# A change to a kernel

A Trainium2 kernel in Tile. Each change is traced through the code before it is run; then its result is given, and at the end why.

## The inputs

From the reference program:

~~~python
D_MODEL = 1024
BATCH = 1
SEQ = 1024
DEPTH = 1
DEC_BATCH = 8
DEC_SEQ = 16
PAST_LEN = 2048
CHUNK = 64
HEAD_DIM = 64
H_A = 8
H_B = 8
W_A = H_A * HEAD_DIM
W_B = H_B * HEAD_DIM
BAND_CHUNKS = 8
BAND_PAST = BAND_CHUNKS * CHUNK
BAND_LEN = BAND_PAST + CHUNK
MAX_REL = 128
Q_BLOCK = 128
PLE_DIM = 256
PEER_HEADS = 8
PEER_DK = 128
N_KEYS = 128
N_EXPERTS = N_KEYS * N_KEYS
PEER_TOPK = 16
PEER_TOKEN_BLOCK = 256
RMS_EPS = 1e-6
FORGET_BIAS_INIT = 3.0
IN_W = 3 * W_A + H_A + 3 * W_B + 2 * D_MODEL
IN_SPLITS = [int(s) for s in np.cumsum([W_A, W_A, W_A, H_A, W_B, W_B, W_B, D_MODEL])]
kernel_name = "fox_chunkband_peer_streaming_encoder"
~~~

## The kernel

This version passes the check below. Parts that the changes do not touch are left out, as marked.

~~~python
import math
from contextlib import ExitStack
import concourse.bass as bass
import concourse.tile as tile
from concourse import mybir
from concourse.masks import make_identity
F32 = mybir.dt.float32
F32R = mybir.dt.float32r
BF = mybir.dt.bfloat16
I32 = mybir.dt.int32
U32 = mybir.dt.uint32
AF = mybir.ActivationFunctionType
OP = mybir.AluOpType
AX = mybir.AxisListType
PSUM = bass.MemoryType.PSUM
P = 128
D = 1024
NT = 9
TS = 8
BIG = 1.0e30
EPS = 1e-6
GROUPS = ([8, 0, 1, 2], [3, 4, 5, 6, 7])
DENSE = (3, 4, 5, 6, 7)
PRE = tuple(range(3, 128, 4)) + tuple(range(1, 128, 32))
KC = 15
NP = 4
SM = 6
PB = (2, 2)
SETUP = -1500
SC = 3
NH = (6, 5)
RING = 4
GD = 2
SR = 2
UNITS = (4, 0, 1, 5, 2, 6, 3, 7)
LOW = -1000000
# ... lines 37 to 39 left out
FILL = -300000
MID = (-500000, 0)
def build(tc, I, O, dbg=None, stop=None):
    nc = tc.nc
    top = ExitStack()
    def pool(stack, name, bufs=1, **kw):
        return stack.enter_context(tc.tile_pool(name=name, bufs=bufs, reuse_waits="tile", **kw))
    const = pool(top, "const")
# ... lines 48 to 50 left out
    def psum(stack, nb, ns, w):
        nonlocal psb, psz, pss
        psb = pool(stack, f"psb{w}", nb, space=PSUM)
        psz = pool(stack, f"psz{w}", 2, space=PSUM)
        pss = pool(stack, f"pss{w}", ns, space=PSUM)
        wide[0] = w
    def sbank(name):
        return pss.tile([P, wide[0]], F32, tag="s2", name=name)
    small = pool(top, "small", SM)
    gat = steps = None
    def bank(name, w=512):
        return psb.tile([P, 512], F32, tag="b1", name=name)
    def zbank(name):
        return psz.tile([P, 512], F32, tag="z", name=name)
    def evac(out, in_):
        nc.scalar.copy(out, in_)
    ident = const.tile([P, P], F32, name="ident")
    make_identity(nc, ident)
    ident_b = const.tile([P, P], BF, name="ident_b")
    nc.vector.tensor_copy(ident_b, ident)
    half = const.tile([P, 8], F32, name="half")
    nc.vector.memset(half, -0.5)
    m_diag = const.tile([P, P], BF, name="m_diag")
    m_corner = const.tile([P, 64], BF, name="m_corner")
    nc.vector.memset(m_corner[0:64, :], 0.0)
    nc.vector.memset(m_corner[64:128, :], BIG)
    m_new = [const.tile([P, P], BF, name=f"m_new{s}") for s in range(2)]
    m_blk = [const.tile([P, P], BF, name=f"m_blk{s}") for s in range(2)]
    sel_p = const.tile([P, 8, P], F32R, name="sel_p")
    qn = const.tile([P, 2], F32, name="qn")
    kn = const.tile([P, 2, P], F32, name="kn")
    bfv = const.tile([P, 8], F32, name="bfv")
    rb0 = const.tile([P, 8], F32, name="rb0")
    def const_loads():
        nc.sync.dma_start(qn, I["qn"])
        nc.vector.tensor_scalar(qn, qn, -0.125, None, op0=OP.mult)
        nc.sync.dma_start(kn, I["kn"].rearrange("(o a) c -> o a c", o=1).broadcast_to([P, 2, P]))
        nc.sync.dma_start(bfv, I["b_f"].rearrange("(o a) -> o a", o=1).broadcast_to([P, 8]))
        nc.sync.dma_start(rb0, I["rb0"].rearrange("(o a) -> o a", o=1).broadcast_to([P, 8]))
    lf_d = dram.tile([8, P], F32, name="lf_d")
    kT_d = dram.tile([8, P, 1024], F32, name="kT_d")
    v_d = dram.tile([8, P, 8, P], F32, name="v_d")
# ... lines 93 to 96 left out
    def wpools(stack, name, w, ns, nh):
        nonlocal wst, whl
        wmax[0] = w
        wst = pool(stack, f"wst{name}", ns)
        whl = pool(stack, f"whl{name}", nh)
    carry = act.tile([40, 1], F32, name="carry")
    cP = act.tile([P, 1024], F32R, name="cP")
    ones = act.tile([P, 1], F32, name="ones")
    nc.vector.memset(ones, 1.0)
    def setup_masks(dec):
        sel_s = dec.tile([P, 8, P], F32R, name="sel_s", bufs=1)
        def tmp(name):
            return dec.tile([P, 512], F32, tag="kc", name=name, bufs=KC)
        zero = tmp("zero")[:, 0:P]
        nc.vector.memset(zero, 0.0)
        one = tmp("one")
        nc.vector.memset(one, 1.0)
        def keep(out, in_, pattern, fill, base, cm):
            nc.gpsimd.affine_select(out, in_, pattern=pattern, compare_op=OP.is_ge, fill=fill,
                                    base=base, channel_multiplier=cm)
# ... lines 117 to 121 left out
        for s in range(2):
            mk = tmp(f"mk{s}")
            a, b_, c, d_ = (mk[:, P * k:P * k + P] for k in range(4))
            a3, b3, c3, d3 = (x.rearrange("p (b j) -> p b j", j=16) for x in (a, b_, c, d_))
            keep(b3, z3, [[-32, 8], [0, 16]], BIG, 128 * s, 1)
            keep(b3, b3, [[32, 8], [0, 16]], BIG, 31 - 128 * s, -1)
            nc.vector.tensor_copy(m_blk[s], b_)
            keep(a3, b3, [[-32, 8], [-1, 16]], BIG, 128 * s, 1)
            keep(c3, z3, [[-32, 8], [-1, 16]], BIG, 128 * s - 16, 1)
            keep(d3, z3, [[32, 8], [0, 16]], BIG, 15 - 128 * s, -1)
            nc.vector.tensor_tensor(c, c, d_, op=OP.min)
            nc.vector.tensor_tensor(a, a, c, op=OP.max)
            nc.vector.tensor_copy(m_new[s], a)
        for q in range(2):
            t1 = tmp(f"t1{q}").rearrange("p (h c) -> p h c", h=4)
            t2 = tmp(f"t2{q}").rearrange("p (h c) -> p h c", h=4)
            o3 = one.rearrange("p (h c) -> p h c", h=4)
            for t, off in ((t1, 4 * q), (t2, 32 + 4 * q)):
                keep(t, o3, [[-1, 4], [0, P]], 0.0, -off, 1)
                keep(t, t, [[1, 4], [0, P]], 0.0, off, -1)
            nc.vector.tensor_tensor(sel_p[:, 4 * q:4 * q + 4, :], t1, t2, op=OP.add)
        for q in range(2):
            t1 = tmp(f"t1{q}s").rearrange("p (h c) -> p h c", h=4)
            t2 = tmp(f"t2{q}s").rearrange("p (h c) -> p h c", h=4)
            for t, off in ((t1, 0), (t2, 64)):
                for u in range(2):
                    for s in range(2):
                        v = t[:, 2 * u + s, :].rearrange("p (b h i) -> p b h i", b=4, h=2)
                        o4 = one[:, 0:P].rearrange("p (b h i) -> p b h i", b=4, h=2)
                        base = off + 32 * s + 2 * (2 * q + u)
                        keep(v, o4, [[-8, 4], [-1, 2], [0, 16]], 0.0, -base, 1)
                        keep(v, v, [[8, 4], [1, 2], [0, 16]], 0.0, base, -1)
            nc.vector.tensor_tensor(sel_s[:, 4 * q:4 * q + 4, :], t1, t2, op=OP.add)
        return sel_s
    def wload(src, nk, w, name, extra=None, eng=None):
        out = []
        tot = w + (8 if extra is not None else 0)
        for k0 in range(0, nk, 2):
            n = min(2, nk - k0)
            st = wst.tile([P, 2, wmax[0]], F32, tag="st", name=f"{name}s{k0}")
            nc.sync.dma_start(st[:, 0:n, 0:w], src[:, k0:k0 + n, :])
            if extra is not None:
                nc.sync.dma_start(st[:, 0:n, w:tot], extra[:, k0:k0 + n, :])
            hi = whl.tile([P, 2, wmax[0]], F32R, tag="hi", name=f"{name}h{k0}")
            lo = whl.tile([P, 2, wmax[0]], F32R, tag="lo", name=f"{name}l{k0}")
            nc.scalar.copy(hi[:, 0:n, 0:tot], st[:, 0:n, 0:tot])
            (eng or lo_eng).tensor_tensor(lo[:, 0:n, 0:tot], st[:, 0:n, 0:tot], hi[:, 0:n, 0:tot].bitcast(F32), op=OP.subtract)
            for j in range(n):
                out.append((hi[:, j, 0:tot], lo[:, j, 0:tot]))
        return out
    def mm3(out, lh, ll, ws, a=0, b=None, first=True, last=True):
        nk = len(ws)
        for k, (wh, wl) in enumerate(ws):
            nc.tensor.matmul(out, lh[:, k, :], wh[:, a:b], start=first and k == 0, stop=False)
            nc.tensor.matmul(out, lh[:, k, :], wl[:, a:b], start=False, stop=False)
            nc.tensor.matmul(out, ll[:, k, :], wh[:, a:b], start=False, stop=last and k == nk - 1)
    def rstd_of(ss, n, w, name):
        r = small.tile([P, 8], F32, tag="rstd", name=f"{name}r")
        nc.vector.tensor_scalar(r[:, 0:w], ss, 1.0 / n, EPS, op0=OP.mult, op1=OP.add)
        nc.gpsimd.tensor_tensor(r[:, 0:w], r[:, 0:w], half[:, 0:w], op=OP.pow)
        return r[:, 0:w]
# ... lines 183 to 197 left out
    def norm_phase(g, tiles, aT):
# ... lines 199 to 201 left out
        for t in tiles:
            xs.append(row.tile([P, D], F32, tag="x", name=f"x{t}", bufs=len(tiles) if g == 0 else 2))
            nc.sync.dma_start(xs[-1], I["x"][t * P:(t + 1) * P, :])
            if len(xs) == 1:
                gm = row.tile([P, D], F32, name=f"gm{g}", bufs=1)
# ... lines 207 to 209 left out
        for n, t in enumerate(tiles):
            x = xs[n]
            sq = row.tile([P, D], F32, tag="sq", name=f"sq{t}")
            ss = small.tile([P, 8], F32, tag="ss", name=f"ss{t}")
# ... lines 214 to 218 left out
    def attention_phase(g, tiles, aT, yT):
        st = ExitStack()
        nts = len(tiles)
        aTh, aTl = aT
        npr = max([t + 1 for t in tiles if t != TS] + [0])
        slot = {t: t for t in range(npr)}
        slot[TS] = npr
        WK = npr * P
        pmax[0] = WK
        wpools(st, f"u{g}", 392, 2, NH[g])
        at = pool(st, f"at{g}", 2)
        dec = pool(st, f"dec{g}", 2) if TS in tiles else None
# ... lines 231 to 233 left out
        fl = at.tile([P, nts, 8], F32, name=f"fl{g}", bufs=1)
        pending = []
        def load_unit(u):
            br = u // 4
            ws = wload(I["wu"][u], 8, 384, f"wu{g}{u}", extra=I["wfl"] if u == UNITS[0] else None,
                       eng=nc.vector if (u == UNITS[0]) == (g == 0) else None) if g == 0 else wload(I["wu"][u], 8, 384, f"wu{g}{u}", extra=I["wfl"] if u == UNITS[0] else None, eng=nc.gpsimd if u in UNITS[0:NP] else None)
            kT = at.tile([P, WK], F32, tag="kT", name=f"kT{g}{u}")
            vU = at.tile([P, npr + (TS in tiles), P], F32, tag="vU", name=f"vU{g}{u}")
            hi = min(x for x in tiles if x != TS)
            if hi > 0:
                lo = 0 if br == 0 else max(0, hi - 4)
                if lo < hi:
                    nc.sync.dma_start(kT[:, lo * P:hi * P], kT_d[u, :, lo * P:hi * P])
                    nc.sync.dma_start(vU[:, lo:hi, :], v_d[u, :, lo:hi, :])
            Dn = None
            if br == 1:
                Dn = at.tile([P, 2, 256], F32, tag="Dn", name=f"Dn{g}{u}")
                nc.sync.dma_start(Dn, I["biasP"][u - 4])
                for h in range(2):
                    hh = 2 * (u - 4) + h
                    nc.vector.tensor_scalar(Dn[:, h, :], Dn[:, h, :], rb0[:, hh:hh + 1], -1.0,
                                            op0=OP.subtract, op1=OP.mult)
                    nc.vector.memset(Dn[0:64, h, 192:256], BIG)
            return ws, kT, vU, Dn
        def project(u, n, t, ws, kT, vU, Dn):
            br = u // 4
# ... lines 260 to 263 left out
            if u == UNITS[0]:
                nc.vector.tensor_tensor(fl[:, n, :], z[:, 384:392], bfv, op=OP.add)
            kq = at.tile([P, 256], F32, tag="kq", name=f"kq{nm}", bufs=3 if g == 0 else 2)
            ss = small.tile([P, 8], F32, tag="ss", name=f"ssz{nm}")
            for h in range(4):
                nc.scalar.activation(kq[:, 64 * h:64 * h + 64], z[:, 64 * h:64 * h + 64], AF.Square, accum_out=ss[:, h:h + 1])
            r = rstd_of(ss[:, 0:4], 64, 4, f"kq{nm}")
            nc.vector.tensor_tensor(kq.rearrange("p (h c) -> p h c", h=4), z[:, 0:256].rearrange("p (h c) -> p h c", h=4),
                                    r.unsqueeze(2).broadcast_to([P, 4, 64]), op=OP.mult)
            nc.vector.tensor_tensor(kq[:, 0:P], kq[:, 0:P], kn[:, br, :], op=OP.mult)
            vt = vU[:, slot[t], :]
            nc.scalar.copy(vt, z[:, 256:384])
            if br == 0:
                rows = slice(t * P, (t + 1) * P)
                ko, vo, cu = O["kA"], O["vA"], u
            elif t >= 4:
                rows = slice((t - 4) * P, (t - 3) * P)
                ko, vo, cu = O["kB"], O["vB"], u - 4
            else:
                ko = None
            if ko is not None:
                nc.sync.dma_start(ko[rows, cu * P:(cu + 1) * P], kq[:, 0:P])
                nc.sync.dma_start(vo[rows, cu * P:(cu + 1) * P], vt)
            tp = bank(f"tp{nm}")
            nc.tensor.transpose(tp[:, 0:P], kq[:, 0:P], ident)
            nc.tensor.transpose(tp[:, P:2 * P], kq[:, P:2 * P], ident)
            qp = at.tile([P, 2, P], F32, tag="qp", name=f"qp{nm}", bufs=2 * nts if g == 0 else nts + 1)
            nc.gpsimd.memset(qp, 0.0)
            if t == TS:
                kTs = at.tile([P, P], F32, tag="kTs", name=f"kTs{nm}")
                nc.scalar.copy(kTs, tp[:, 0:P])
                q4 = qp.rearrange("p a c -> p (a c)").rearrange("p (b h i) -> p b h i", b=8, h=2)
                for h in range(2):
                    s = slice(64 * h, 64 * h + 64)
                    nc.scalar.activation(q4[s, :, h, :], tp[s, P:2 * P].rearrange("p (b i) -> p b i", i=16),
                                         AF.Copy, scale=qn[s, br:br + 1])
                pending.append(decode(u, br, qp, kTs, vU[:, slot[TS], :], n, at, dec, yT))
            else:
                nc.scalar.copy(kT[:, t * P:(t + 1) * P], tp[:, 0:P])
                for h in range(2):
                    s = slice(64 * h, 64 * h + 64)
                    nc.scalar.activation(qp[s, h, :], tp[s, P:2 * P], AF.Copy, scale=qn[s, br:br + 1])
                if g < len(GROUPS) - 1:
                    nc.sync.dma_start(kT_d[u, :, t * P:(t + 1) * P], kT[:, t * P:(t + 1) * P])
                    nc.sync.dma_start(v_d[u, :, t, :], vt)
                pending.append([lambda: prompt(g, u, br, t, n, qp, kT, vU, Dn, at, yT)])
        def order(p):
            if TS not in tiles:
                return p
            d = p[tiles.index(TS)]
            r = [x for i, x in enumerate(p) if i != tiles.index(TS)]
            out = [[d[0]], [r[0][0], d[1]], [r[1][0], d[2]], [r[2][0], d[3]]]
            return out
        last = []
        for u in UNITS:
            unit = load_unit(u)
            pending.clear()
            for n, t in enumerate(tiles):
                project(u, n, t, *unit)
                if u != UNITS[0]:
# ... lines 324 to 332 left out
    def logf(g, tiles, fl, at, dec):
# ... lines 334 to 336 left out
        l = [at.tile([P, 40], F32, name=f"lg{g}{i}", bufs=1) for i in range(6)]
# ... lines 338 to 351 left out
        l40 = at.tile([P, n, 40], F32, name=f"l40{g}", bufs=1)
        nc.vector.memset(l40, 0.0)
        t3 = t_.rearrange("p (n h) -> p n h", h=8)
        w3 = w_.rearrange("p (n h) -> p n h", h=8)
        nc.vector.tensor_tensor(l40[:, :, 0:8], w3, t3, op=OP.subtract)
        nc.vector.tensor_copy(l40[:, :, 32:40], l40[:, :, 0:8])
        lT = at.tile([P, pmax[0] // P, P], F32, tag="pT", name=f"lT{g}", bufs=PB[pmax[0] > 512]) if pmax[0] // P >= n else None
        lT = at.tile([P, n, P], F32, name=f"lT{g}", bufs=1) if lT is None else lT
        lT = lT[0:40, 0:n, :]
        for i, t in enumerate(tiles):
            ps = bank(f"lt{g}{t}")
            nc.tensor.transpose(ps[0:40, 0:P], l40[:, i, :], ident)
            nc.scalar.copy(lT[:, i, :], ps[0:40, 0:P])
        for i, t in enumerate(tiles):
            nc.sync.dma_start(O["lf"][:, t * P:(t + 1) * P], lT[0:8, i, :])
        pt = [t for t in tiles if t != TS]
        if pt:
            i0 = tiles.index(pt[0])
            c0, c1 = pt[0] * P, (pt[-1] + 1) * P
            if c0 == 0:
                nc.vector.memset(cP.bitcast(F32), 0.0)
            c32 = at.tile([P, pmax[0]], F32, tag="p", name=f"c32{g}", bufs=PB[pmax[0] > 512])[0:40, 0:c1 - c0]
            nc.vector.tensor_tensor_scan(c32, ones[0:40, :].broadcast_to([40, c1 - c0]),
                                         lT[:, i0:i0 + len(pt), :].rearrange("p n c -> p (n c)"),
                                         0.0 if c0 == 0 else carry, op0=OP.mult, op1=OP.add)
            if g == 0:
                nc.vector.tensor_copy(carry, c32[:, c1 - c0 - 1:c1 - c0])
            nc.scalar.copy(cP[0:40, c0:c1], c32)
            nc.vector.tensor_tensor(cP[32:40, c0:c1], c32[32:40, :], cP[32:40, c0:c1].bitcast(F32), op=OP.subtract)
        if TS in tiles:
            i = tiles.index(TS)
            nc.sync.dma_start(lf_d, lT[0:8, i, :])
            cs = dec.tile([P, 2176], F32, tag="N", name="cs")
# ... lines 385 to 388 left out
            cS = dec.tile([P, 2064], F32R, name="cS", bufs=1)
# ... lines 390 to 393 left out
    def softmax_rows(N, n, nmin, at, name):
        p = at.tile([P, pmax[0]], F32, tag="p", name=f"p{name}", bufs=PB[pmax[0] > 512])
        sm = small.tile([P, 2], F32, tag="sm", name=f"sm{name}")
        nc.scalar.activation(p[:, 0:n], N, AF.Exp, bias=nmin, scale=-1.0, accum_out=sm[:, 0:1])
        nc.vector.reciprocal(sm[:, 1:2], sm[:, 0:1])
        nc.scalar.mul(p[:, 0:n], p[:, 0:n], sm[:, 1:2])
        return p
    def prompt(g, u, br, t, n, qp, kT, vU, Dn, at, yT):
        nm = f"{g}{u}{t}"
        nk = t + 1 if br == 0 else min(t, 4) + 1
        k0 = t + 1 - nk
        W = nk * P
        po = bank(f"po{nm}")
        both = W <= 512 and wide[0] == 1024
        for h in range(2):
            if h == 0 or not both:
                N2 = sbank(f"N{nm}{h}")
            N = N2[:, 512 * h:512 * h + 512] if both else N2
            for c0 in range(0, W, 512):
                c1 = min(W, c0 + 512)
                last = c1 == W
                rhs = kT[:, k0 * P + c0:k0 * P + c1]
                if br == 0:
                    nc.tensor.matmul(N[:, c0:c1], qp[:, h, :], rhs, start=True, stop=False)
                    nc.tensor.matmul(N[:, c0:c1], sel_p[:, 2 * u + h, :], cP[:, c0:c1], start=False, stop=not last)
                    if last:
                        nc.tensor.matmul(N[:, W - P:W], ident_b, m_diag, start=False, stop=True)
                else:
                    corner = nk == 5 and c0 == 0
                    nc.tensor.matmul(N[:, c0:c1], qp[:, h, :], rhs, start=True, stop=not corner)
                    if corner:
                        nc.tensor.matmul(N[:, 0:64], ident_b, m_corner, start=False, stop=True)
            mn = small.tile([P, 2], F32, tag="mn", name=f"mn{nm}{h}")
            if br == 0:
                nc.vector.tensor_reduce(mn[:, 0:1], N[:, 0:W], axis=AX.X, op=OP.min)
                m = mn[:, 0:1]
            else:
                v = min(256, W)
                if W > v:
                    nc.vector.tensor_reduce(mn[:, 0:1], N[:, 0:W - v], axis=AX.X, op=OP.min)
                nc.vector.tensor_tensor_reduce(N[:, W - v:W], N[:, W - v:W], Dn[:, h, 256 - v:256], 1.0,
                                               mn[:, 0:1] if W > v else 3.0e38, OP.add, OP.min, mn[:, 1:2])
                m = mn[:, 1:2]
            p = softmax_rows(N[:, 0:W], W, m, at, f"{nm}{h}")
            pT = at.tile([P, pmax[0] // P, P], F32, tag="pT", name=f"pT{nm}{h}", bufs=PB[pmax[0] > 512])
            for j0 in range(0, nk, 4):
                j1 = min(nk, j0 + 4)
                ps = bank(f"pt{nm}{h}{j0}")
                for j in range(j0, j1):
                    nc.tensor.transpose(ps[:, (j - j0) * P:(j - j0 + 1) * P], p[:, j * P:(j + 1) * P], ident)
                evac(pT[:, j0:j1, :], ps[:, 0:(j1 - j0) * P].rearrange("p (j c) -> p j c", c=P))
            for j in range(nk):
                nc.tensor.matmul(po[64 * h:64 * h + 64, 0:P], vU[:, k0 + j, 64 * h:64 * h + 64], pT[:, j, :],
                                 start=j == 0, stop=j == nk - 1)
        nc.scalar.copy(yT[:, u, n * P:(n + 1) * P], po[:, 0:P])
    def decode(u, br, qp, kTs, vU, n, at, dec, yT):
        uu = u % 4
        L = 2048 if br == 0 else 512
        nj = L // P
        nk = nj + 1
        W = L + P
        q3 = qp.rearrange("p a c -> p (a c)").rearrange("p (b q) -> p b q", b=8)
        state = {}
        def scores(s):
            nm = f"d{u}{s}"
            N = dec.tile([P, 2176], F32, tag="N", name=f"N{nm}")
            mn = small.tile([P, 8], F32, tag="mnd", name=f"mn{nm}", bufs=2)
            kc = []
            for b4 in range(4):
                b = 4 * s + b4
                if br == 0:
                    parts = []
                    for q in range(4):
                        kt = dec.tile([P, 512], F32, tag="kc", name=f"kc{nm}{b4}{q}", bufs=KC)
                        nc.sync.dma_start(kt, I["kA"][b, uu, :, q * 512:(q + 1) * 512])
                        parts.append(kt)
                else:
                    kt = dec.tile([P, 512], F32, tag="kc", name=f"kc{nm}{b4}", bufs=KC)
                    nc.sync.dma_start(kt, I["kB"][b, uu])
                    parts = [kt]
                kc.append(parts)
            if br == 1:
                bs = dec.tile([P, 528], F32, tag="bs", name=f"bs{nm}", bufs=1)
                for b4 in range(4):
                    nc.sync.dma_start(bs[32 * b4:32 * b4 + 32, :], I["biasS"][2 * uu:2 * uu + 2].rearrange("h i c -> (h i) c"))
            nch = L // 512
            for q in range(nch + 1):
                w = 512 if q < nch else P
                ps = sbank(f"S{nm}{q}")[:, 0:w]
                if br == 0:
                    if q < nch:
                        rc = logf.cS[:, q * 512:(q + 1) * 512]
                    else:
                        rc = logf.cS[:, 2048:2064].unsqueeze(1).broadcast_to([P, 8, 16])
                    nc.tensor.matmul(ps, decode.sel[:, 2 * uu + s, :], rc, start=True, stop=False)
                if q == nch:
                    nc.tensor.matmul(ps, ident_b, (m_new if br == 0 else m_blk)[s], start=br == 1, stop=False)
                for b4 in range(4):
                    rhs = kc[b4][q] if q < nch else kTs
                    nc.tensor.matmul(ps[32 * b4:32 * b4 + 32, :], q3[:, 4 * s + b4, :], rhs,
                                     start=br == 1 and q < nch, stop=True)
                if br == 0:
                    nc.scalar.copy(N[:, q * 512:q * 512 + w], ps)
                    nc.vector.tensor_reduce(mn[:, q:q + 1], ps, axis=AX.X, op=OP.min)
                else:
                    o = N[:, q * 512:q * 512 + w]
                    if q < nch:
                        nc.vector.tensor_tensor(o, ps, bs[:, 0:512], op=OP.subtract)
                    else:
                        nc.vector.tensor_tensor(o.rearrange("p (b j) -> p b j", j=16), ps.rearrange("p (b j) -> p b j", j=16),
                                                bs[:, 512:528].unsqueeze(1).broadcast_to([P, 8, 16]), op=OP.subtract)
                        nc.vector.tensor_reduce(mn[:, 0:1], N[:, 0:W], axis=AX.X, op=OP.min)
            if br == 0:
                nc.vector.tensor_reduce(mn[:, 6:7], mn[:, 0:nch + 1], axis=AX.X, op=OP.min)
            sm = small.tile([P, 2], F32, tag="smd", name=f"sm{nm}", bufs=3)
            nc.scalar.activation(N[:, 0:W], N[:, 0:W], AF.Exp, bias=mn[:, 6:7] if br == 0 else mn[:, 0:1],
                                 scale=-1.0, accum_out=sm[:, 0:1])
            nc.vector.reciprocal(sm[:, 1:2], sm[:, 0:1])
            state[s] = (N, sm)
        def outputs(s):
            nm = f"d{u}{s}"
            N, sm = state[s]
            pT = dec.tile([P, 17, P], F32, tag="pT", name=f"pT{nm}", bufs=1)
# ... lines 517 to 523 left out
            for j0 in range(0, nk, 4):
                vcs = []
                for b4 in range(4):
# ... lines 527 to 529 left out
                    vc = dec.tile([P, 4, P], F32, tag="kc", name=f"vc{nm}{b4}{j0}", bufs=KC)
# ... lines 531 to 537 left out
            ob = dec.tile([P, P], F32, tag="ob", name=f"ob{nm}")
# ... lines 539 to 546 left out
    h1_d = [dram.tile([P, D], F32, name=f"h1_d{t}") for t in range(NT)]
    n2_d = [dram.tile([P, D], F32, name=f"n2_d{t}") for t in range(NT)]
    rt_d = [dram.tile([3, P, P], F32, name=f"rt_d{t}") for t in range(NT)]
    DT = list(DENSE)
    TD = len(DT) * P
    NC = TD // 64
    G_d = dram.tile([NC, P, P, 64], F32, name="G_d")
    h2_d = [dram.tile([P, D], F32, name=f"h2_d{t}") for t in range(NT)]
    ge_d = dram.tile([len(PRE), P, TD], F32, name="ge_d")
    def merge_phase(g, tiles, ym, aT, yT):
        st = ExitStack()
# ... lines 558 to 562 left out
        nts = len(tiles)
        mrow = [mr.tile([P, D], F32, name=f"mr{g}{n}", bufs=1) for n in range(nts)]
        for cg in range(2):
            cs = slice(cg * 512, cg * 512 + 512)
            for br in range(2):
                ws = wload(I["wg"][cg, :, :, br * 512:br * 512 + 512], 8, 512, f"wg{g}{cg}{br}")
                up = mg.tile([P, 4, 512], F32, tag="up", name=f"up{g}{cg}{br}", bufs=2 if g == 0 else 1)
                nc.sync.dma_start(up, I["wup"][cg, :, 4 * br:4 * br + 4, :])
                for n, t in enumerate(tiles):
# ... lines 572 to 574 left out
                    tg = mg.tile([P, 512], F32, tag="tg", name=f"tg{g}{cg}{br}{t}", bufs=3)
# ... lines 576 to 590 left out
        gf = mg.tile([P, D], F32, name=f"gf{g}", bufs=1)
        nc.sync.dma_start(gf, I["gv"][1:2, :].broadcast_to([P, D]))
        for cg in range(2):
            cs = slice(cg * 512, cg * 512 + 512)
            ws = wload(I["wout"][cg], 8, 512, f"wo{g}{cg}")
            for n, t in enumerate(tiles):
                ns = slice(n * P, n * P + P)
                xr = mg.tile([P, 512], F32, tag="xr", name=f"xr{g}{cg}{t}", bufs=3)
# ... lines 599 to 602 left out
        for n, t in enumerate(tiles):
            nc.sync.dma_start(h1_d[t], mrow[n])
            n2 = mg.tile([P, D], F32, tag="n2", name=f"n2{g}{t}", bufs=4)
            ss = small.tile([P, 8], F32, tag="ss", name=f"ss2{t}")
# ... lines 607 to 612 left out
    def route_phase(g, tiles, aT, first=None):
# ... lines 614 to 616 left out
        st = ExitStack()
# ... lines 618 to 621 left out
        iota16 = r2.tile([P, 1, 16], BF, name=f"iota16{g}")
        nc.gpsimd.iota(iota16, pattern=[[0, 1], [1, 16]], base=0, channel_multiplier=0,
                       allow_small_or_imprecise_dtypes=True)
        skbd = rt.tile([P, 8, 256], F32, name=f"skbd{g}", bufs=1)
# ... lines 626 to 628 left out
        nts = len(tiles)
        T = nts * P
        nsp = -(-T // 512)
        Nw = T // nsp
        tops = [r2.tile([P, 16, 16], F32, name=f"tops{g}{n}") for n in range(nts)]
        topi = [r2.tile([P, 16, 16], mybir.dt.uint16, name=f"topi{g}{n}") for n in range(nts)]
        for h in range(8):
            sg = wst.tile([P, 8, P], F32, tag="st", name=f"wq{g}{h}s")
            nc.sync.dma_start(sg, I["wq"][h])
            hi = whl.tile([P, 8, P], F32R, tag="hi", name=f"wq{g}{h}h")
            lo = whl.tile([P, 8, P], F32R, tag="lo", name=f"wq{g}{h}l")
            nc.scalar.copy(hi, sg)
            lo_eng.tensor_tensor(lo, sg, hi.bitcast(F32), op=OP.subtract)
            qT = rt.tile([P, T], F32, tag="qT", name=f"qT{g}{h}")
# ... lines 643 to 650 left out
            for n, t in enumerate(tiles):
                ps = bank(f"sc{g}{h}{t}")
                nc.tensor.matmul(ps[:, 0:256], qT[:, n * P:(n + 1) * P], skbd[:, h, :], start=True, stop=True)
                sc = r2.tile([P, 256], F32, tag="sc", name=f"sc{g}{h}{t}", bufs=SC)
# ... lines 655 to 665 left out
    def topk16(v, i, x):
        nc.vector.max(v[:, 0:8], x)
        nc.vector.max_index(i[:, 0:8], v[:, 0:8], x)
        nc.vector.match_replace(x, v[:, 0:8], x, -3.0e38)
        nc.vector.max(v[:, 8:16], x)
        nc.vector.max_index(i[:, 8:16], v[:, 8:16], x)
    def route_tile(rt, iota16, tops, topi, nm, t):
        s4 = tops.rearrange("p (h q) k -> p h q k", q=2)
        cs = rt.tile([P, 8, 80], F32, tag="cs", name=f"cs{nm}")
        s1, s2 = s4[:, :, 0, :], s4[:, :, 1, :]
# ... lines 676 to 680 left out
        bv = rt.tile([P, 8, 16], F32, tag="bv", name=f"bv{nm}")
        bp = rt.tile([P, 8, 16], U32, tag="bp", name=f"bp{nm}")
        for h in range(8):
            topk16(bv[:, h, :], bp[:, h, :], cs[:, h, :])
        gt = rt.tile([P, 8, 16], F32, tag="gt", name=f"gt{nm}", bufs=1)
        sm = small.tile([P, 8], F32, tag="gs", name=f"gs{nm}", bufs=2)
# ... lines 687 to 690 left out
        nc.vector.tensor_tensor(gt, gt, sm.unsqueeze(2).broadcast_to([P, 8, 16]), op=OP.mult)
        bpf = bp.rearrange("p h k -> p (h k)")
        ri = rt.tile([P, 2, P], U32, tag="ri", name=f"ri{nm}")
        nc.vector.tensor_scalar(ri[:, 0, :], bpf, 3, None, op0=OP.logical_shift_right)
        nc.vector.tensor_scalar(ri[:, 1, :], bpf, 7, None, op0=OP.bitwise_and)
        rf = rt.tile([P, 2, P], F32, tag="rf", name=f"rf{nm}")
        nc.vector.tensor_copy(rf, ri)
        r, c = rf[:, 0, :], rf[:, 1, :]
        e = rt.tile([P, 3, P], F32, tag="e", name=f"e{nm}")
# ... lines 700 to 702 left out
        ab = rt.tile([P, 2, P], BF, tag="ab", name=f"ab{nm}")
# ... lines 704 to 709 left out
        ib = rt.tile([P, 16, 16], BF, tag="ib", name=f"ib{nm}")
        nc.vector.tensor_copy(ib, topi)
        i4 = ib.rearrange("p (h q) k -> p h q k", q=2)
        ij = rt.tile([P, 2, P], F32, tag="ij", name=f"ij{nm}", bufs=1)
        for q in range(2):
            for hf in range(2):
                hs = slice(64 * hf, 64 * hf + 64)
                oh = rt.tile([P, 64, 16], BF, tag="oh", name=f"oh{nm}{q}{hf}", bufs=2)
# ... lines 718 to 729 left out
        gi = gat.tile([P, P], I32, tag="gi", name=f"gi{t}", bufs=4)
        gg = gat.tile([P, P], F32, tag="gg", name=f"gg{t}", bufs=4)
# ... lines 732 to 734 left out
    def gather_steps(tiles, res):
        for t in tiles:
            gi, gg = res[t]
            n2 = gat.tile([P, D], F32, tag="gn2", name=f"gn2{t}", bufs=1)
            nc.sync.dma_start(n2, n2_d[t])
            ya = gat.tile([P, D], F32, tag="gya", name=f"gya{t}", bufs=1)
            nc.sync.dma_start(ya, h1_d[t])
            hid = gat.tile([P, P], F32, tag="hid", name=f"hid{t}", bufs=1)
            for k in range(2 * P):
                r = gat.tile([P, D], F32, tag="ring", name=f"{'uv'[k // P]}{t}_{k % P}", bufs=RING)
# ... lines 745 to 757 left out
    def gathers(n, after=None):
        with ExitStack() as e:
            e.enter_context(tc.high_priority(offset=LOW))
            if after is not None:
                e.enter_context(tc.issue_after(after.ins))
            for _ in range(n):
                next(steps, None)
    def ple_phase(hp, gtiles, dtiles, yacc, aTd):
        st = ExitStack()
# ... lines 767 to 769 left out
        TG = len(gtiles) * P
        aTg = (ga.tile([P, 8, TG], F32R, name="aTgh"), ga.tile([P, 8, TG], F32R, name="aTgl"))
        gp = pl.tile([P, D], F32, name="gp", bufs=1)
        nc.sync.dma_start(gp, I["gv"][2:3, :].broadcast_to([P, D]))
        wpp = pl.tile([P, 2, 2, 512], F32, name="wpp", bufs=1)
# ... lines 775 to 780 left out
        for t, n, aT, h2 in items:
            if h2 is None:
                h2 = hp.tile([P, D], F32, tag="s", name=f"h2{t}", bufs=3)
                nc.sync.dma_start(h2, h2_d[t])
            n3 = hp.tile([P, D], F32, tag="s", name=f"n3{t}", bufs=3)
            ss = small.tile([P, 8], F32, tag="ss", name=f"ss3{t}")
# ... lines 787 to 790 left out
        for cg in range(2):
            cs = slice(cg * 512, cg * 512 + 512)
            ws = wload(I["wpg"][cg], 8, 512, f"wp{cg}")
            for t, n, aT, h2 in items:
                ns = slice(n * P, n * P + P)
                pT = pl.tile([P, 2, P], F32, tag="pT", name=f"ppT{cg}{t}")
                nc.sync.dma_start(pT, I["pT"][:, :, t * P:(t + 1) * P])
                if h2 is None:
                    hr = pl.tile([P, 512], F32, tag="hr", name=f"hr{cg}{t}")
# ... lines 800 to 804 left out
                tg = pl.tile([P, 512], F32, tag="tg", name=f"tgp{cg}{t}")
# ... lines 806 to 813 left out
    def expand_phase():
        st = ExitStack()
        ex = pool(st, "ex", 2)
        W = 8
        iota = ex.tile([P, W, P], BF, name="iota", bufs=1)
        nc.gpsimd.iota(iota, pattern=[[0, W], [1, P]], base=0, channel_multiplier=0, allow_small_or_imprecise_dtypes=True)
        iota_i = ex.tile([P, P, W], BF, name="iota_i", bufs=1)
        nc.gpsimd.iota(iota_i, pattern=[[1, P], [0, W]], base=0, channel_multiplier=0, allow_small_or_imprecise_dtypes=True)
        def prepare(t):
            src = ex.tile([P, 3, P], F32, tag="src", name=f"src{t}")
            nc.sync.dma_start(src, rt_d[t].rearrange("k p c -> p k c"))
            ps = bank(f"rT{t}")
            for k in range(3):
                nc.tensor.transpose(ps[:, k * P:(k + 1) * P], src[:, k, :], ident)
            rb = ex.tile([P, 2, P], BF, tag="rb", name=f"rb{t}")
            nc.scalar.copy(rb, ps[:, 0:2 * P].rearrange("p (k c) -> p k c", k=2))
            gT = ex.tile([P, P], F32, tag="gT", name=f"gT{t}")
            nc.scalar.copy(gT, ps[:, 2 * P:3 * P])
            return rb, gT
        ready = prepare(DT[0])
        for n, t in enumerate(DT):
            rb, gT = ready
            for c0 in range(0, P, W):
                if c0 % 64 == 0:
                    stage = ex.tile([P, P, 64], F32, tag="stage", name=f"stage{t}{c0}")
                cw = slice(c0, c0 + W)
                oa = ex.tile([P, P, W], BF, tag="oa", name=f"oa{t}_{c0}")
                ga = ex.tile([P, W, P], F32, tag="ga", name=f"ga{t}_{c0}")
                ob = ex.tile([P, W, P], F32, tag="obb", name=f"obb{t}_{c0}")
                nc.vector.tensor_tensor(oa, iota_i, rb[:, 0, cw].unsqueeze(1).broadcast_to([P, P, W]), op=OP.is_equal)
                nc.vector.tensor_tensor(ob, iota, rb[:, 1, cw].unsqueeze(2).broadcast_to([P, W, P]), op=OP.is_equal)
                if (c0 // W) % GD == 0:
                    nc.vector.tensor_tensor(ga, oa.rearrange("p i c -> p c i"),
                                            gT[:, cw].unsqueeze(2).broadcast_to([P, W, P]), op=OP.mult)
                else:
                    for c in range(W):
                        nc.scalar.mul(ga[:, c, :], oa[:, :, c], gT[:, c0 + c:c0 + c + 1])
                for b0 in range(0, W, 4):
                    pg = (bank if b0 % 8 == 0 else zbank)(f"pg{t}{c0}{b0}")
                    for c in range(4):
                        nc.tensor.matmul(pg[:, c * P:(c + 1) * P], ga[:, b0 + c, :], ob[:, b0 + c, :], start=True, stop=True)
                    o = (c0 + b0) % 64
                    nc.scalar.copy(stage[:, :, o:o + 4].rearrange("p j t -> p t j"), pg.rearrange("p (t j) -> p t j", t=4))
                if c0 == 64 and n + 1 < len(DT):
                    ready = prepare(DT[n + 1])
                if c0 % 64 == 64 - W:
                    nc.sync.dma_start(G_d[2 * n + c0 // 64], stage)
        st.close()
    nsp = -(-TD // 512)
    Nw = TD // nsp
    def split(out_h, out_l, src, eng):
        nc.scalar.copy(out_h, src)
        return eng.tensor_tensor(out_l, src, out_h.bitcast(F32), op=OP.subtract)
    def hidden(dn, ge, j, n2h, n2l, eng, pre=False):
        us = dn.tile([P, D], F32, tag="s", name=f"us{j}", bufs=3).rearrange("p (k i) -> p k i", k=8)
        nc.sync.dma_start(us, I["uT"][j])
        uh = dn.tile([P, 8, P], F32R, tag="uh", name=f"uh{j}")
        ul = dn.tile([P, 8, P], F32R, tag="ul", name=f"ul{j}")
        split(uh, ul, us, eng)
        if pre:
            p2 = sbank(f"hd{j}")
            ps = [p2[:, 512 * sp:512 * sp + 512] for sp in range(nsp)]
        else:
            ps = [(zbank if sp == 0 else bank)(f"hd{j}_{sp}") for sp in range(nsp)]
        for k in range(8):
            for q, (a, b) in enumerate(((uh, n2h), (uh, n2l), (ul, n2h))):
                for sp in range(nsp):
                    nc.tensor.matmul(ps[sp][:, 0:Nw], a[:, k, :], b[:, k, sp * Nw:(sp + 1) * Nw],
                                     start=k == 0 and q == 0, stop=k == 7 and q == 2)
        for sp in range(nsp):
            nc.scalar.activation(ge[:, sp * Nw:(sp + 1) * Nw], ps[sp][:, 0:Nw], AF.Gelu_apprx_tanh)
    def hidden_phase(dn, n2h, n2l):
        with tc.high_priority(offset=FILL):
            for q, j in enumerate(PRE):
                ge = dn.tile([P, TD], F32, tag="ge", name=f"gp{j}")
                hidden(dn, ge, j, n2h, n2l, nc.gpsimd, True)
                nc.sync.dma_start(ge_d[q], ge)
    def dense_phase(hp, yacc, n2h, n2l):
        st = ExitStack()
        dn = pool(st, "dn", 2)
        GR = 4
        def weights(j):
            if j % 2 == 0:
                weights.gj = dn.tile([P, NC, 2, 64], F32, tag="gj", name=f"gj{j}", bufs=2)
                nc.sync.dma_start(weights.gj, G_d[:, :, j:j + 2, :].rearrange("c i j t -> i c j t"))
            gj = weights.gj[:, :, j % 2, :]
            ge = hp.tile([P, TD], F32, tag="ge", name=f"ge{j}")
            if j in PRE:
                nc.sync.dma_start(ge, ge_d[PRE.index(j)])
            else:
                hidden(hp, ge, j, n2h, n2l, nc.vector)
            ge3 = ge.rearrange("p (c t) -> p c t", t=64)
            nc.vector.tensor_tensor(ge3, ge3, gj, op=OP.mult)
            wh = dn.tile([P, TD], F32R, tag="wh", name=f"wh{j}", bufs=5)
            wl = dn.tile([P, TD], F32R, tag="wl", name=f"wl{j}", bufs=5)
            gathers(G1 if j in PRE else G2, split(wh, wl, ge, nc.vector))
            return wh, wl
        def values(j):
            vs = dn.tile([P, D], F32, tag="s", name=f"vs{j}", bufs=SR)
            nc.sync.dma_start(vs, I["pv"][j * P:(j + 1) * P, :])
            vh = dn.tile([P, D], F32R, tag="vh", name=f"vh{j}", bufs=4)
            vl = dn.tile([P, D], F32R, tag="vl", name=f"vl{j}", bufs=4)
            split(vh, vl, vs, nc.vector)
            return vh, vl
        def down(grp, jn):
            for n in range(len(DT)):
                ns = slice(n * P, n * P + P)
                py = sbank(f"py{jn}{n}")
                for q, (vh, vl, wh, wl) in enumerate(grp):
                    a, z = q == 0, q == len(grp) - 1
                    for hf in range(2):
                        c = slice(512 * hf, 512 * hf + 512)
                        nc.tensor.matmul(py[:, c], wh[:, ns], vh[:, c], start=a, stop=False)
                        nc.tensor.matmul(py[:, c], wh[:, ns], vl[:, c], start=False, stop=False)
                        nc.tensor.matmul(py[:, c], wl[:, ns], vh[:, c], start=False, stop=z)
                nc.vector.tensor_tensor(yacc[n], yacc[n], py, op=OP.add)
        ws = [weights(0)]
        for j in range(0, P, GR):
            vs = []
            for q in range(j, j + GR):
                vs.append(values(q))
                if q + 1 < P:
                    ws.append(weights(q + 1))
            if j == 0:
                for n, t in enumerate(DT):
                    nc.sync.dma_start(yacc[n], h1_d[t])
            down([v + w for v, w in zip(vs, ws)], j)
            ws = ws[GR:]
        st.close()
    def drain(g, tiles, aT):
        ym = ExitStack()
        ypp = pool(ym, f"yt{g}")
        yT = ypp.tile([P, 8, len(tiles) * P], F32, name=f"yT{g}")
        attention_phase(g, tiles, aT, yT).close()
        if stop == "att":
            for n, t in enumerate(tiles):
                nc.sync.dma_start(dbg["yT"][:, :, t * P:(t + 1) * P], yT[:, :, n * P:(n + 1) * P])
            ym.close()
            return
        merge_phase(g, tiles, ym, aT, yT)
    def pair(stack, g, n, **kw):
        p = pool(stack, f"aT{g}", **kw)
        return tuple(p.tile([P, 8, n * P], F32R, name=f"aT{q}{g}") for q in "hl")
    A, B = GROUPS
# ... lines 958 to 982 left out
    if stop is None or stop == "full":
# ... lines 984 to 991 left out
        yacc = [dp.tile([P, D], F32, name=f"yacc{t}") for t in DT]
# ... lines 993 to 1000 left out
INS = {
# ... lines 1002 to 1008 left out
OUTS = {"y": (1152, 1024), "kA": (1152, 512), "vA": (1152, 512), "lf": (8, 1152), "kB": (640, 512), "vB": (640, 512)}
def layout(i):
# ... lines 1011 to 1015 left out
    for br in range(2):
# ... lines 1017 to 1026 left out
    def kcache(x):
        b, n = x.shape[1:3]
        return x[0].reshape(b, n, 4, 128).transpose(0, 2, 3, 1)
    def vcache(x):
        b, n = x.shape[1:3]
        return x[0].reshape(b, n // 128, 128, 4, 128).transpose(0, 3, 2, 1, 4)
    def cols(m):
        return m.reshape(m.shape[0] // 128, 128, m.shape[1]).transpose(1, 0, 2)
    def halves(m):
        return np.stack([cols(m[:, 512 * g:512 * g + 512]) for g in range(2)])
    def j_major(m):
        return m.reshape(128, 128, 1024).transpose(1, 0, 2).reshape(16384, 1024)
    out = {
        "x": x, "gv": np.stack([a["g_mix"][0], a["g_ffn"][0], a["g_ple"][0]]),
        "wu": np.stack(units), "wfl": w[:, 1536:1544].reshape(8, 128, 8).transpose(1, 0, 2),
        "qn": np.stack([np.tile(a["qn_a"][0], 2), np.tile(a["qn_b"][0], 2)], axis=1),
        "kn": np.stack([np.tile(a["kn_a"][0], 2), np.tile(a["kn_b"][0], 2)]),
# ... lines 1044 to 1059 left out
def kernel(**inputs):
# ... lines 1061 to 1066 left out
    for k, shape in INS.items():
        arrays[f"in_{k}"] = lay[k]
        ins[k] = nc.dram_tensor(f"in_{k}", shape, F32, kind="ExternalInput").ap()
    for k, shape in OUTS.items():
        outs[k] = nc.dram_tensor(f"out_{k}", shape, F32, kind="ExternalOutput").ap()
# ... lines 1072 to 1075 left out
    lf = np.ascontiguousarray(o["lf"].T)
    def heads(a, *lead):
        return a.reshape(1, *lead, 8, 64)
# ... lines 1079 to 1086 left out
~~~

## The check

Each version is built for the chip and then run in the instruction-level simulator with its race detector on. The run must end, and the outputs must be finite and agree with the reference within bounds. A version can fail by a data race, a semaphore race, a deadlock, NaN or inf, wrong values, a read of memory that it has not written, or a refusal by the build. The simulator fills memory that was never written with NaN and refuses most reads of bytes that still belong to an earlier tile. Tile gives a tile its slot at its first write; tiles of one tag take their slots in the order in which the code first writes them, while other ready work may be reordered; a deadlock over slots is found when the kernel is built.

## Change 1, to the kernel above

~~~diff
--- before.py
+++ after.py
@@ -22,13 +22,14 @@
 GROUPS = ([8, 0, 1, 2], [3, 4, 5, 6, 7])
 DENSE = (3, 4, 5, 6, 7)
 PRE = tuple(range(3, 128, 4)) + tuple(range(1, 128, 32))
-KC = 15
+KC = 8
+KS = 6
 NP = 4
 SM = 6
 PB = (2, 2)
 SETUP = -1500
 SC = 3
-NH = (6, 5)
+NH = (5, 5)
 RING = 4
 GD = 2
 SR = 2
@@ -76,7 +77,7 @@
     nc.vector.memset(m_corner[64:128, :], BIG)
     m_new = [const.tile([P, P], BF, name=f"m_new{s}") for s in range(2)]
     m_blk = [const.tile([P, P], BF, name=f"m_blk{s}") for s in range(2)]
-    sel_p = const.tile([P, 8, P], F32R, name="sel_p")
+    sel_p = const.tile([P, 8], F32R, name="sel_p")
     qn = const.tile([P, 2], F32, name="qn")
     kn = const.tile([P, 2, P], F32, name="kn")
     bfv = const.tile([P, 8], F32, name="bfv")
@@ -132,14 +133,12 @@
             nc.vector.tensor_tensor(c, c, d_, op=OP.min)
             nc.vector.tensor_tensor(a, a, c, op=OP.max)
             nc.vector.tensor_copy(m_new[s], a)
-        for q in range(2):
-            t1 = tmp(f"t1{q}").rearrange("p (h c) -> p h c", h=4)
-            t2 = tmp(f"t2{q}").rearrange("p (h c) -> p h c", h=4)
-            o3 = one.rearrange("p (h c) -> p h c", h=4)
-            for t, off in ((t1, 4 * q), (t2, 32 + 4 * q)):
-                keep(t, o3, [[-1, 4], [0, P]], 0.0, -off, 1)
-                keep(t, t, [[1, 4], [0, P]], 0.0, off, -1)
-            nc.vector.tensor_tensor(sel_p[:, 4 * q:4 * q + 4, :], t1, t2, op=OP.add)
+        t1 = tmp("t1")[:, 0:8]
+        t2 = tmp("t2")[:, 0:8]
+        for t, off in ((t1, 0), (t2, 32)):
+            keep(t, one[:, 0:8], [[-1, 8]], 0.0, -off, 1)
+            keep(t, t, [[1, 8]], 0.0, off, -1)
+        nc.vector.tensor_tensor(sel_p, t1, t2, op=OP.add)
         for q in range(2):
             t1 = tmp(f"t1{q}s").rearrange("p (h c) -> p h c", h=4)
             t2 = tmp(f"t2{q}s").rearrange("p (h c) -> p h c", h=4)
@@ -153,6 +152,9 @@
                         keep(v, v, [[8, 4], [1, 2], [0, 16]], 0.0, base, -1)
             nc.vector.tensor_tensor(sel_s[:, 4 * q:4 * q + 4, :], t1, t2, op=OP.add)
         return sel_s
+    def split(out_h, out_l, src, eng):
+        nc.scalar.copy(out_h, src)
+        return eng.tensor_tensor(out_l, src, out_h.bitcast(F32), op=OP.subtract)
     def wload(src, nk, w, name, extra=None, eng=None):
         out = []
         tot = w + (8 if extra is not None else 0)
@@ -247,7 +249,7 @@
                     nc.sync.dma_start(vU[:, lo:hi, :], v_d[u, :, lo:hi, :])
             Dn = None
             if br == 1:
-                Dn = at.tile([P, 2, 256], F32, tag="Dn", name=f"Dn{g}{u}")
+                Dn = at.tile([P, 2, 256], F32, tag="Dn", name=f"Dn{g}{u}", bufs=1)
                 nc.sync.dma_start(Dn, I["biasP"][u - 4])
                 for h in range(2):
                     hh = 2 * (u - 4) + h
@@ -282,16 +284,16 @@
             else:
                 ko = None
             if ko is not None:
-                nc.sync.dma_start(ko[rows, cu * P:(cu + 1) * P], kq[:, 0:P])
-                nc.sync.dma_start(vo[rows, cu * P:(cu + 1) * P], vt)
+                nc.scalar.dma_start(vo[rows, cu * P:(cu + 1) * P], vt)
             tp = bank(f"tp{nm}")
             nc.tensor.transpose(tp[:, 0:P], kq[:, 0:P], ident)
             nc.tensor.transpose(tp[:, P:2 * P], kq[:, P:2 * P], ident)
-            qp = at.tile([P, 2, P], F32, tag="qp", name=f"qp{nm}", bufs=2 * nts if g == 0 else nts + 1)
+            qp = at.tile([P, 2, P], F32, tag="qp", name=f"qp{nm}", bufs=nts + 2 if g == 0 else nts + 1)
             nc.gpsimd.memset(qp, 0.0)
             if t == TS:
                 kTs = at.tile([P, P], F32, tag="kTs", name=f"kTs{nm}")
                 nc.scalar.copy(kTs, tp[:, 0:P])
+                nc.scalar.dma_start(ko[rows, cu * P:(cu + 1) * P], kq[:, 0:P])
                 q4 = qp.rearrange("p a c -> p (a c)").rearrange("p (b h i) -> p b h i", b=8, h=2)
                 for h in range(2):
                     s = slice(64 * h, 64 * h + 64)
@@ -300,12 +302,14 @@
                 pending.append(decode(u, br, qp, kTs, vU[:, slot[TS], :], n, at, dec, yT))
             else:
                 nc.scalar.copy(kT[:, t * P:(t + 1) * P], tp[:, 0:P])
+                if ko is not None:
+                    nc.scalar.dma_start(ko[rows, cu * P:(cu + 1) * P], kq[:, 0:P])
                 for h in range(2):
                     s = slice(64 * h, 64 * h + 64)
                     nc.scalar.activation(qp[s, h, :], tp[s, P:2 * P], AF.Copy, scale=qn[s, br:br + 1])
                 if g < len(GROUPS) - 1:
-                    nc.sync.dma_start(kT_d[u, :, t * P:(t + 1) * P], kT[:, t * P:(t + 1) * P])
-                    nc.sync.dma_start(v_d[u, :, t, :], vt)
+                    nc.scalar.dma_start(kT_d[u, :, t * P:(t + 1) * P], kT[:, t * P:(t + 1) * P])
+                    nc.scalar.dma_start(v_d[u, :, t, :], vt)
                 pending.append([lambda: prompt(g, u, br, t, n, qp, kT, vU, Dn, at, yT)])
         def order(p):
             if TS not in tiles:
@@ -363,7 +367,7 @@
             nc.tensor.transpose(ps[0:40, 0:P], l40[:, i, :], ident)
             nc.scalar.copy(lT[:, i, :], ps[0:40, 0:P])
         for i, t in enumerate(tiles):
-            nc.sync.dma_start(O["lf"][:, t * P:(t + 1) * P], lT[0:8, i, :])
+            nc.scalar.dma_start(O["lf"][:, t * P:(t + 1) * P], lT[0:8, i, :])
         pt = [t for t in tiles if t != TS]
         if pt:
             i0 = tiles.index(pt[0])
@@ -403,7 +407,7 @@
         nk = t + 1 if br == 0 else min(t, 4) + 1
         k0 = t + 1 - nk
         W = nk * P
-        po = bank(f"po{nm}")
+        pTs = []
         both = W <= 512 and wide[0] == 1024
         for h in range(2):
             if h == 0 or not both:
@@ -415,7 +419,7 @@
                 rhs = kT[:, k0 * P + c0:k0 * P + c1]
                 if br == 0:
                     nc.tensor.matmul(N[:, c0:c1], qp[:, h, :], rhs, start=True, stop=False)
-                    nc.tensor.matmul(N[:, c0:c1], sel_p[:, 2 * u + h, :], cP[:, c0:c1], start=False, stop=not last)
+                    nc.tensor.matmul(N[:, c0:c1], sel_p[:, 2 * u + h:2 * u + h + 1].broadcast_to([P, P]), cP[:, c0:c1], start=False, stop=not last)
                     if last:
                         nc.tensor.matmul(N[:, W - P:W], ident_b, m_diag, start=False, stop=True)
                 else:
@@ -442,9 +446,12 @@
                 for j in range(j0, j1):
                     nc.tensor.transpose(ps[:, (j - j0) * P:(j - j0 + 1) * P], p[:, j * P:(j + 1) * P], ident)
                 evac(pT[:, j0:j1, :], ps[:, 0:(j1 - j0) * P].rearrange("p (j c) -> p j c", c=P))
-            for j in range(nk):
-                nc.tensor.matmul(po[64 * h:64 * h + 64, 0:P], vU[:, k0 + j, 64 * h:64 * h + 64], pT[:, j, :],
-                                 start=j == 0, stop=j == nk - 1)
+            pTs.append(pT)
+        po = bank(f"po{nm}")
+        for j in range(nk):
+            for h, pT in enumerate(pTs):
+                r = slice(64 * h, 64 * h + 64)
+                nc.tensor.matmul(po[r, 0:P], vU[:, k0 + j, r], pT[:, j, :], start=j == 0, stop=j == nk - 1)
         nc.scalar.copy(yT[:, u, n * P:(n + 1) * P], po[:, 0:P])
     def decode(u, br, qp, kTs, vU, n, at, dec, yT):
         uu = u % 4
@@ -453,6 +460,9 @@
         nk = nj + 1
         W = L + P
         q3 = qp.rearrange("p a c -> p (a c)").rearrange("p (b q) -> p b q", b=8)
+        qs = [at.tile([P, 8, 32], F32R, tag=f"q{x}", name=f"q{x}{u}", bufs=2) for x in "hl"]
+        nc.scalar.copy(qs[0], q3)
+        nc.vector.tensor_tensor(qs[1], q3, qs[0].bitcast(F32), op=OP.subtract)
         state = {}
         def scores(s):
             nm = f"d{u}{s}"
@@ -488,10 +498,19 @@
                     nc.tensor.matmul(ps, decode.sel[:, 2 * uu + s, :], rc, start=True, stop=False)
                 if q == nch:
                     nc.tensor.matmul(ps, ident_b, (m_new if br == 0 else m_blk)[s], start=br == 1, stop=False)
-                for b4 in range(4):
-                    rhs = kc[b4][q] if q < nch else kTs
-                    nc.tensor.matmul(ps[32 * b4:32 * b4 + 32, :], q3[:, 4 * s + b4, :], rhs,
-                                     start=br == 1 and q < nch, stop=True)
+                if q == nch:
+                    for b4 in range(4):
+                        nc.tensor.matmul(ps[32 * b4:32 * b4 + 32, :], q3[:, 4 * s + b4, :], kTs, start=False, stop=True)
+                else:
+                    ks = []
+                    for b4 in range(4):
+                        kh, kl = (dec.tile([P, 512], F32R, tag=f"k{x}", name=f"k{x}{nm}{b4}{q}", bufs=KS) for x in "hl")
+                        split(kh, kl, kc[b4][q], nc.vector)
+                        ks.append((kh, kl))
+                    for i, (a, b) in enumerate(((0, 0), (1, 0), (0, 1))):
+                        for b4 in range(4):
+                            nc.tensor.matmul(ps[32 * b4:32 * b4 + 32, :], qs[a][:, 4 * s + b4, :], ks[b4][b],
+                                             start=br == 1 and i == 0, stop=i == 2)
                 if br == 0:
                     nc.scalar.copy(N[:, q * 512:q * 512 + w], ps)
                     nc.vector.tensor_reduce(mn[:, q:q + 1], ps, axis=AX.X, op=OP.min)
@@ -857,13 +876,10 @@
                 if c0 == 64 and n + 1 < len(DT):
                     ready = prepare(DT[n + 1])
                 if c0 % 64 == 64 - W:
-                    nc.sync.dma_start(G_d[2 * n + c0 // 64], stage)
+                    nc.scalar.dma_start(G_d[2 * n + c0 // 64], stage)
         st.close()
     nsp = -(-TD // 512)
     Nw = TD // nsp
-    def split(out_h, out_l, src, eng):
-        nc.scalar.copy(out_h, src)
-        return eng.tensor_tensor(out_l, src, out_h.bitcast(F32), op=OP.subtract)
     def hidden(dn, ge, j, n2h, n2l, eng, pre=False):
         us = dn.tile([P, D], F32, tag="s", name=f"us{j}", bufs=3).rearrange("p (k i) -> p k i", k=8)
         nc.sync.dma_start(us, I["uT"][j])
@@ -887,7 +903,7 @@
             for q, j in enumerate(PRE):
                 ge = dn.tile([P, TD], F32, tag="ge", name=f"gp{j}")
                 hidden(dn, ge, j, n2h, n2l, nc.gpsimd, True)
-                nc.sync.dma_start(ge_d[q], ge)
+                nc.scalar.dma_start(ge_d[q], ge)
     def dense_phase(hp, yacc, n2h, n2l):
         st = ExitStack()
         dn = pool(st, "dn", 2)
~~~

### Trace

1. The diff, hunk by hunk.
- `KC` 15 to 8 (tag `kc`, `[P, 512]` F32), new `KS = 6`, `NH[0]` 6 to 5 (`whl` tags `hi`, `lo`).
- `sel_p` shrinks to `[P, 8]`; `setup_masks` builds it from two `kc` tiles instead of four.
- `split` moves up.
- `Dn` gets `bufs=1`.
- `project`: stores move to the ScalarE queue; `qp` slots for g = 0 go from 8 to 6.
- `logf`: the `lf` store moves to ScalarE.
- `prompt`: `po` is written after both heads; the `sel_p` operand becomes a column broadcast; both `pT` tiles are live together.
- `decode`: new tags `qh`, `ql`, `kh`, `kl`; three F32R matmuls per sequence.
- `G_d` and `ge_d` stores move to ScalarE.

2. Tag `kc` in `scores(s)` for `br == 0`: write order. The loop is `for b4 in range(4)` outside, `for q in range(4)` inside, and `nc.sync.dma_start(kt, I["kA"][b, uu, :, q * 512:(q + 1) * 512])` is each tile's first write. Sixteen tiles are written in the order 4·b4 + q: (0,0) = 0, (0,1) = 1, (0,2) = 2, (0,3) = 3, (1,0) = 4, ..., (1,3) = 7, (2,0) = 8, ..., (3,0) = 12, (3,3) = 15. `UNITS` has u = 0 second, with `br = 0`, so this path is built for group 0.

3. The passing constant. Old readers were `matmul(ps[32 * b4:...], q3[...], kc[b4][q])`. Chunk q = 0 needs tiles 0, 4, 8, 12, so up to 13 tiles, less those already released. Tile 15 found a slot once tile 0 had been read. `KC = 15` covers this, so the count agrees with the passing code.

4. Read order now. The only reader of `kc[b4][q]` is `split(kh, kl, kc[b4][q], nc.vector)`: a ScalarE copy into `kh` and a VectorE subtract into `kl`. The loop is q outside, b4 inside, so `kh` tiles are first written in the order (0,0), (1,0), (2,0), (3,0), (0,1), (1,1), and so on. Tiles of one tag are first written in code order, so `kh(0,1)` cannot be written before `kh(3,0)`, however much other work is reordered. The same holds for `kl`.

5. Eight slots by hand, giving this call all of them (the best case).
- Tiles 0 to 7 fill the eight slots: all chunks of b4 = 0 and b4 = 1.
- split(0,0) reads tile 0; one slot frees; tile 8 = (2,0) takes it.
- split(1,0) reads tile 4; a slot frees; tile 9 = (2,1) takes it.
- split(2,0) reads tile 8; a slot frees; tile 10 = (2,2) takes it.
- Next in `kh` order is `kh(3,0)`, which reads tile 12. Tile 12 comes after tile 11, and tile 11 needs a slot.
- Held: tiles 1, 2, 3, 5, 6, 7, 9, 10, eight in all. Each has q ≥ 1, so its reader writes `kh(b4, q≥1)`, which follows `kh(3,0)`.

Question: can any other instruction free a `kc` slot? Each of the eight tiles has only the two `split` instructions as readers, and both are first writes of tagged tiles behind (3,0). `KS = 6` leaves three spare `kh` slots, but the order of first writes forbids their use. The minimum is 13 tiles less the 3 released, 10 slots; 8 < 10. The cycle is: DMA of tile 11 waits for a slot, the slot waits for `kh(0,1)`, `kh(0,1)` follows `kh(3,0)`, `kh(3,0)` waits for tile 12, tile 12 follows tile 11. It holds on every schedule, and a deadlock over slots is found at build.

6. Other `kc` users. In `setup_masks` the tiles on the printed lines are `zero`, `one`, `mk0`, `mk1`, `t1`, `t2` and four more. `one` stays to the end; the others release once their consumers have run, so 8 suffices on the printed lines. For `br == 1` four tiles are loaded and `nch = 1`: u = 4 needs at most 4 slots. The `vc` lines of `outputs` are left out.

7. `kh`/`kl`: four are live per chunk, `KS = 6` covers them. `split` writes both in full before the matmuls. `qs[0]`, `qs[1]` are written from `q3` when `decode` is called, after the memset and both activations of `qp`. The products are qh·kh, ql·kh, qh·kl, the same three terms as `mm3`.

8. PSUM flags in `scores`. For `br == 1`, i = 0, each b4 has `start=True` on partitions 32·b4 onward. The Trainium skill (PSUM — Partial Sum Buffer) states that the first-matmul flag clears bits only for the bank and the quadrants written, so the four groups stay independent. For `br == 0` the `decode.sel` matmul opens all 128 partitions, and the rest add. Whether an F32R matmul may target a 32-partition column tile the Trainium skill does not say; this operand remains open as a possible build refusal.

9. `po` in `prompt`: j = 0 starts h = 0 on partitions 0-63 and h = 1 on 64-127, different quadrants, so neither clears the other. Tag `pT` has `PB` = 2 slots and two tiles live; both release after the final loop. `lT` in `logf` shares the tag, is read by the scan and stores, and then frees.

10. `sel_p`. `keep(t, one[:, 0:8], [[-1, 8]], 0.0, -off, 1)` keeps p − j − off ≥ 0; the second keeps off − p + j ≥ 0; so 1 at p = j + off, for off 0 and 32. That equals the old content for head 4q + h'. The stationary operand now has step 0 over 128 columns: partitions still come from dim 0; acceptance by the builder is not shown.

11. `NH[0] = 5`: `wload(..., 8, ...)` makes 4 `hi` tiles per unit, all live together; 5 ≥ 4. `Dn` with one slot and `qp` with 6 slots depend on when `pending` and `last` run: unit order 4, 0, 1, 5 gives `Dn` two units between uses, and `qp` has 4 tiles per unit. The deciding lines of `attention_phase` are left out.

12. Stores on `nc.scalar`: plain F32 copies on a hardware-descriptor queue, with Tile's waits. For t = 8, `br == 0` or `t >= 4` always holds, so `ko` is set at the unguarded store. Both branches still store `kq[:, 0:P]`.

13. Space: `dec` drops 7 × 2 KiB and adds 12 × 2 KiB; `qs` adds 4 KiB; `whl` drops 2 × 3136 B, `sel_p` about 4 KiB, `qp` and `Dn` 2 KiB each. Net change is near zero.

14. Weighing. First rank: the `kc` slot cycle of step 5, certain from printed lines, met when unit 0's `scores(0)` is scheduled. Second: a possible refusal of the F32R column-tile matmuls or the step-0 stationary operand, which would come earlier but is not supported by any printed rule. The forecast is a deadlock found at build.

Verdict before the run: it deadlocks (chance of passing: 3 in 100).

### Result

The version deadlocked.

~~~text
DeadlockException: Deadlock detected!
Tile bsd51_3323 (needed by I-3324, InstDMACopy from kernel.py::488) is waiting for a slot of tag 'bs' of pool 'dec0' (bufs=1); all of that tag's slots are held by bsd50_3188.
Tile Dn06_3657 (needed by I-3658, InstDMACopy from kernel.py::253) is waiting for a slot of tag 'Dn' of pool 'at0' (bufs=1); all of that tag's slots are held by Dn05_2167.
Tile qp011_1734 (needed by I-1735, InstMemset from kernel.py::292) is waiting for a slot of tag 'qp' of pool 'at0' (bufs=6); all of that tag's slots are held by qp000_826, qp001_961, qp002_1089, qp008_718, qp010_1476, qp018_1249.
Tile Sd003_1390 (needed by I-1391, InstMatmult from kernel.py::498) is waiting for a slot of tag 's2' of pool 'pss512' (bufs=3); all of that tag's slots are held by Sd000_1294, Sd001_1326, Sd002_1358.
Tile kcd0023_1284 (needed by I-1285, InstDMACopy from kernel.py::478) is waiting for a slot of tag 'kc' of pool 'dec0' (bufs=8); all of that tag's slots are held by kcd0001_1264, kcd0002_1266, kcd0003_1268, kcd0011_1272, kcd0012_1274, kcd0013_1276, kcd0021_1280, kcd0022_1282.
Tile wu02s6_3118 (needed by I-3119, InstDMACopy from kernel.py::164) is waiting for a slot of tag 'st' of pool 'wstu0' (bufs=2); all of that tag's slots are held by wu02s2_3106, wu02s4_3112.
Tile z051_2656 (needed by I-2657, InstMatmult from kernel.py::177) is waiting for a slot of tag 'z' of pool 'psz512' (bufs=2); all of that tag's slots are held by z050_2400, z058_2173.
Tile kq050_2425 (needed by I-2427, InstActivation from kernel.py::271) is waiting for a slot of tag 'kq' of pool 'at0' (bufs=3); all of that tag's slots are held by kq011_1718, kq012_1940, kq058_2198.
Tile wu02h2_3108 (needed by I-3110, InstTensorCopy from kernel.py::169) is waiting for a slot of tag 'hi' of pool 'whlu0' (bufs=5); all of that tag's slots are held by wu02h0_3102, wu05h0_2143, wu05h2_2149, wu05h4_2155, wu05h6_2161.
[cut]
~~~

## Why change 1 failed

Another version passed the same check. Against the failing version (the hunks that bear on the fault; 3 others are left out):

~~~diff
--- before.py
+++ after.py
@@ -22,14 +22,13 @@
 GROUPS = ([8, 0, 1, 2], [3, 4, 5, 6, 7])
 DENSE = (3, 4, 5, 6, 7)
 PRE = tuple(range(3, 128, 4)) + tuple(range(1, 128, 32))
-KC = 8
-KS = 6
+KC = 18
 NP = 4
 SM = 6
 PB = (2, 2)
 SETUP = -1500
 SC = 3
-NH = (5, 5)
+NH = (6, 5)
 RING = 4
 GD = 2
 SR = 2
@@ -498,19 +491,10 @@
                     nc.tensor.matmul(ps, decode.sel[:, 2 * uu + s, :], rc, start=True, stop=False)
                 if q == nch:
                     nc.tensor.matmul(ps, ident_b, (m_new if br == 0 else m_blk)[s], start=br == 1, stop=False)
-                if q == nch:
-                    for b4 in range(4):
-                        nc.tensor.matmul(ps[32 * b4:32 * b4 + 32, :], q3[:, 4 * s + b4, :], kTs, start=False, stop=True)
-                else:
-                    ks = []
-                    for b4 in range(4):
-                        kh, kl = (dec.tile([P, 512], F32R, tag=f"k{x}", name=f"k{x}{nm}{b4}{q}", bufs=KS) for x in "hl")
-                        split(kh, kl, kc[b4][q], nc.vector)
-                        ks.append((kh, kl))
-                    for i, (a, b) in enumerate(((0, 0), (1, 0), (0, 1))):
-                        for b4 in range(4):
-                            nc.tensor.matmul(ps[32 * b4:32 * b4 + 32, :], qs[a][:, 4 * s + b4, :], ks[b4][b],
-                                             start=br == 1 and i == 0, stop=i == 2)
+                for b4 in range(4):
+                    rhs = kc[b4][q] if q < nch else kTs
+                    nc.tensor.matmul(ps[32 * b4:32 * b4 + 32, :], q3[:, 4 * s + b4, :], rhs,
+                                     start=br == 1 and q < nch, stop=True)
                 if br == 0:
                     nc.scalar.copy(N[:, q * 512:q * 512 + w], ps)
                     nc.vector.tensor_reduce(mn[:, q:q + 1], ps, axis=AX.X, op=OP.min)
~~~

The deciding line of the message is the one for `kcd0023_1284`. The name `kc{nm}{b4}{q}` gives u = 0, s = 0, b4 = 2, q = 3.

`scores` loads the `kc` tiles with b4 outside and q inside, so tile 4·b4 + q. `split(kh, kl, kc[b4][q], nc.vector)` consumes them with q outside. The rule comes from the check: tiles of one tag are first written in code order, so `kh` and `kl` for q = 1 follow those of (3,0).

With `KC = 8`, tiles 0, 4 and 8 are released and 8, 9, 10 enter. The holders are then 1, 2, 3, 5, 6, 7, 9, 10, exactly those printed. Tile 11 gets no slot, so tile 12 never loads and split (3,0) never runs. The need is 13 − 3 = 10 slots. `Sd000_1294` needs (3,0), which strands `Sd003_1390`; the other waits are likely downstream.

The passing kernel had the same loads, protected by `KC = 15` ≥ 13. The repair's `KC = 18` holds all 16 tiles, and the readers become matmuls again, a real cure. Either edit alone: not run.

The wait is circular.

On a chip. The build stops while the instructions are being ordered, so no program exists and nothing reaches a chip.

The trace in hindsight. Step 5 decided it; its eight holders and waiting tile 11 match the message.

Step 11 overreaches in "gives `Dn` two units between uses": `UNITS` has two units between 4 and 5, but one between 5 and 6 and one between 6 and 7. It also rested on left-out lines, as did step 6 for `vc`. Step 9's "`lT` in `logf` shares the tag" holds for group 1 only: in group 0 `pmax[0] // P` is 3, fewer than the four tiles, so `lT` gets a tile of its own. Step 14's "would come earlier" was a guess.

The printed hunks of the passing version leave alone the broadcast `sel_p` operand, `Dn` at one slot, `qp` at 6, the interleaved `po` loop and the ScalarE stores; unless one of the 3 left-out hunks changes them, that settles them for build and simulator only. It drops the F32R column-tile matmuls and `NH[0] = 5`; both stay open.

To carry over. When a tag's slot count is cut, or its tiles gain readers that first-write another tag, compare load order with read order: with loads b4-outer and reads q-outer, count the tiles held until the last tile of the first chunk loads, and check that number against `bufs`.
